# A change to a kernel

A Trainium2 kernel in Tile. Each change is traced through the code before it is run; then its result is given, and at the end why.

## The inputs

From the reference program:

~~~python
D_MODEL = 2048
BATCH = 1
SEQ = 512
DEPTH = 1
CONV_WIDTH = 3
CONV_GROUPS = 8
D_CONV = D_MODEL // 2
HGRN_HEADS = 8
HGRN_DK = 128
HGRN_DV = (D_MODEL // 2) // HGRN_HEADS
D_HGRN_K = HGRN_HEADS * HGRN_DK
D_HGRN_V = HGRN_HEADS * HGRN_DV
CHUNK = 64
D_FF = ((8 * D_MODEL // 3 + 255) // 256) * 256
N_MOD = 6
EPS = 1e-6
SPLITS = (D_CONV, D_CONV, D_CONV, D_HGRN_K, D_HGRN_K, D_HGRN_V, D_HGRN_V, D_MODEL, D_MODEL)
D_IN = sum(SPLITS)
kernel_name = "hybrid_conv_hgrn2_gated_merge_block"
_drawn_inputs = setup_inputs
def setup_inputs(seed: int = 0) -> dict:
    key = jax.random.key(seed)
    ks = jax.random.split(key, 20)
    def nrm(k, shape, fan_in):
        return jax.random.normal(k, shape, jnp.float32) * (fan_in ** -0.5)
    def gain(k, shape):
        return 1.0 + 0.02 * jax.random.normal(k, shape, jnp.float32)
    return {
        "x": jax.random.normal(ks[0], (BATCH, SEQ, D_MODEL), jnp.float32),
        "c": jax.random.normal(ks[1], (BATCH, D_MODEL), jnp.float32),
        "w_ada": nrm(ks[2], (DEPTH, D_MODEL, N_MOD * D_MODEL), D_MODEL) * 0.5,
        "b_ada": 0.02 * jax.random.normal(ks[3], (DEPTH, N_MOD * D_MODEL), jnp.float32),
        "norm_mix_g": gain(ks[4], (DEPTH, D_MODEL)),
        "w_in": nrm(ks[5], (DEPTH, D_MODEL, D_IN), D_MODEL),
        "conv_w": nrm(ks[6], (DEPTH, CONV_WIDTH, D_CONV), CONV_WIDTH),
        "lb_param": jax.random.normal(ks[7], (DEPTH + 1, D_HGRN_K), jnp.float32),
        "gnorm_g": gain(ks[8], (DEPTH, HGRN_DV)),
        "w_conv_out": nrm(ks[9], (DEPTH, D_CONV, D_MODEL), D_CONV),
        "w_hgrn_out": nrm(ks[10], (DEPTH, D_HGRN_V, D_MODEL), D_HGRN_V),
        "w_o": nrm(ks[11], (DEPTH, D_MODEL, D_MODEL), D_MODEL),
        "norm_ffn_g": gain(ks[12], (DEPTH, D_MODEL)),
        "w_ffn_gate": nrm(ks[13], (DEPTH, D_MODEL, D_FF), D_MODEL),
        "w_ffn_up": nrm(ks[14], (DEPTH, D_MODEL, D_FF), D_MODEL),
        "w_ffn_down": nrm(ks[15], (DEPTH, D_FF, D_MODEL), D_FF),
        "norm_final_g": gain(ks[16], (D_MODEL,)),
    }
def setup_inputs(seed=0):
    import zlib
    import numpy as np
    out = dict(_drawn_inputs(seed))
    spreads = {}
    factors = {'norm_mix_g': 7.437,
     'lb_param': 21.726,
     'gnorm_g': 200.0,
     'norm_ffn_g': 64.0,
     'norm_final_g': 24.111}
    for name, (base, spread) in spreads.items():
        noise = np.random.default_rng([zlib.crc32(name.encode()), seed]).standard_normal(out[name].shape)
        drawn = base * np.exp(spread * noise) if base else spread * noise
        out[name] = __import__('jax').numpy.asarray(drawn.astype(out[name].dtype))
    for name, factor in factors.items():
        out[name] = (out[name] * factor).astype(out[name].dtype)
    return out
~~~

## The kernel

This version passes the check below. Parts that the changes do not touch are left out, as marked.

~~~python
from contextlib import ExitStack
import concourse.bass as bass
import concourse.tile as tile
from concourse import mybir
from concourse._compat import with_exitstack
F32 = mybir.dt.float32
F32R = mybir.dt.float32r
U32 = mybir.dt.uint32
AF = mybir.ActivationFunctionType
ALU = mybir.AluOpType
P = 128
T = 512
D = 2048
KC = 16
EPS = 1e-6
LEVELS = (32, 16, 8, 4, 2, 1)
NLV = len(LEVELS) + 1
LOOK = 2
ULOOK = 2
MODS_RATE = 0.8
NS = 7
EARLY = 3
HCB = 5
COL_C = 0
COL_B = 16
COL_GM = 112
COL_GF = 128
COL_GL = 144
COL_GN = 160
COL_LB = 161
COL_CW = 177
NCOL = 201
GUARD_T = 2.0 ** -32
GUARD_A = 2.0 ** 64 - 2.0 ** 40
GUARD_C = -64.0 * 0.6931471805599453 / GUARD_A
@with_exitstack
def hybrid_block_kernel(ctx: ExitStack, tc: tile.TileContext, xt, cols, wam, war, wst, win, wco, who, wo, wg, wu, wd,
                        cf, out):
    nc = tc.nc
    cnt = [0]
    def nm(s):
        cnt[0] += 1
        return f"{s}{cnt[0]}"
    pp = ctx.enter_context(tc.tile_pool(name="persist", bufs=1, reuse_waits="tile"))
    xpool = ctx.enter_context(tc.tile_pool(name="xact", bufs=8, reuse_waits="tile"))
    s1 = ctx.enter_context(ExitStack())
    r1 = ctx.enter_context(ExitStack())
    cp = r1.enter_context(tc.tile_pool(name="const", bufs=1, side="right", reuse_waits="tile"))
    wmp = r1.enter_context(tc.tile_pool(name="wmod", bufs=2, side="right", reuse_waits="tile"))
    wp = s1.enter_context(tc.tile_pool(name="wts", bufs=3, reuse_waits="tile"))
    bpool = s1.enter_context(tc.tile_pool(name="actb", bufs=5, reuse_waits="tile"))
    opool = r1.enter_context(tc.tile_pool(name="acto", bufs=8, side="right", reuse_waits="tile"))
    hpool = s1.enter_context(tc.tile_pool(name="acth", bufs=16, reuse_waits="tile"))
    pools = {"x": xpool, "b": bpool, "o": opool, "h": hpool}
    def psum_pools(stack, *kinds):
        return [stack.enter_context(tc.tile_pool(name=f"{k}ps{nm('')}", bufs=n, space=bass.MemoryType.PSUM, reuse_waits="tile"))
                for k, n in kinds]
# ... lines 58 to 60 left out
    def act(dt=F32, shape=(P, 2, T), g="b"):
        return pools[g].tile(list(shape), dt, tag="act" + g, name=nm(g))
    def aux(shape=(P, T)):
        return psp["aux"].tile(list(shape), F32, tag="aux", name=nm("x"))
    def mmt(shape=(P, 2, T)):
        return psp["mm"].tile(list(shape), F32, tag="mm", name=nm("m"))
    V, S, G, TE = nc.vector, nc.scalar, nc.gpsimd, nc.tensor
    cfs = cp.tile([P, 640 + 64 * NLV], F32, name="cfs")
    ones = pp.tile([P, P], F32, name="ones")
    col = pp.tile([P, NCOL], F32, name="col")
# ... lines 71 to 76 left out
    csil = cp.tile([P, KC], F32, name="csil")
    modc = pp.tile([P, 96], F32, name="modc")
    lbc = cp.tile([P, 64], F32, name="lbc")
    smat = cp.tile([P, 2, 4, P], F32, name="smat")
    epsc = pp.tile([P, 1], F32, name="epsc")
    rt = pp.tile([P, T], F32, name="rt")
    accs = pp.tile([P, T], F32, name="accs")
    rowt = rt
    G.memset(epsc, EPS)
    def flat(t):
        return t.rearrange("p a b -> p (a b)")
    wlist = []
    wstate = {"dma": 0, "prep": 0, "use": 0, "raw": {}, "hl": {}}
    def w_dma():
        i = wstate["dma"]
        if i >= len(wlist):
            return
        raw = wp.tile([P, 1024], F32, tag="raw", name=nm("wr"))
        nw = wlist[i].shape[-1]
        nc.sync.dma_start(raw[:, 0:nw], wlist[i])
        wstate["raw"][i] = raw
        wstate["dma"] = i + 1
    def w_prep():
# ... lines 100 to 104 left out
        raw = wstate["raw"].pop(i)
        hi = wp.tile([P, 4, 256], F32R, tag="hi", name=nm("wh"))
        lo = wp.tile([P, 4, 256], F32R, tag="lo", name=nm("wl"))
# ... lines 108 to 112 left out
    def next_w(look=LOOK):
        i = wstate["use"]
        while wstate["prep"] <= min(i + look, len(wlist) - 1):
            w_prep()
        while wstate["dma"] <= min(i + look + 1, len(wlist) - 1):
            w_dma()
        wstate["use"] = i + 1
        return wstate["hl"].pop(i)
    background = []
    slow = {"gen": None, "rate": 0.0, "credit": 0.0}
    def slow_step(k=None):
        slow["credit"] += slow["rate"]
        while slow["gen"] is not None and (slow["credit"] >= 1.0 or k == "all"):
            slow["credit"] -= 1.0
            try:
                next(slow["gen"])
            except StopIteration:
                slow["gen"] = None
    def bg(n=1):
        slow_step()
        for _ in range(n):
            while background:
                try:
                    next(background[0])
                    break
                except StopIteration:
                    background.pop(0)
    def drain():
        while background:
            bg()
    def split(src, g="b"):
        hi, lo = act(F32R, g=g), act(F32R, g=g)
        S.copy(flat(hi), flat(src))
        V.tensor_tensor(flat(lo), flat(src), flat(hi).bitcast(F32), op=ALU.subtract)
        return hi, lo
    def kslice(pairs, kc):
        hi, lo = pairs[kc // 2]
        return hi[:, kc % 2, :], lo[:, kc % 2, :]
    ALL = slice(0, T)
    HALF = (slice(0, T // 2), slice(T // 2, T))
    def mm3(ps, w, kc, n, a, first, last, tok=ALL):
        hi, lo = w
        ah, al = a[0][:, tok], a[1][:, tok]
        wh = hi[:, kc, n * P:(n + 1) * P]
        wl = lo[:, kc, n * P:(n + 1) * P]
        TE.matmul(ps, wh, ah, start=first, stop=False)
        TE.matmul(ps, wh, al, start=False, stop=False)
        TE.matmul(ps, wl, ah, start=False, stop=last)
    def proj(pairs, nkq, k0=0, nbg=1):
        ps = mmt()
        for kq in range(nkq):
            w = next_w()
            for kc in range(4):
                a = kslice(pairs, k0 + kq * 4 + kc)
                for n in range(2):
                    mm3(ps[:, n, :], w, kc, n, a, kq == 0 and kc == 0, kq == nkq - 1 and kc == 3)
            bg(nbg)
        return ps
    def proj_tok(pairs, tok, hook):
        ps = mmt()
        for kq in range(4):
            w = next_w()
            for kc in range(4):
                a = kslice(pairs, kq * 4 + kc)
                for n in range(2):
                    mm3(ps[:, n, tok], w, kc, n, a, kq == 0 and kc == 0, kq == 3 and kc == 3, tok)
            hook()
        return ps
    def rstd(ps, n, t, tok=ALL):
        S.activation(t[:, tok], ps, AF.Sqrt, bias=epsc, scale=1.0 / n)
        V.reciprocal(t[:, tok], t[:, tok])
        return t
    def bc2(a):
        return a.unsqueeze(1).to_broadcast([P, 2, T])
    def winblk(j):
        return [win[j, kq] for kq in range(4)]
# ... lines 189 to 212 left out
        sq = act()
# ... lines 214 to 223 left out
    def mods_mm(n):
        aps = aux()
        for kq in range(4):
            wt = act(g="o")
            nc.sync.dma_start(flat(wt), wam[n, kq])
            wv = flat(wt).rearrange("p (k n) -> p k n", k=4)
            for k in range(4):
                TE.matmul(aps[32 * k:32 * k + 32, 0:256], c32v[:, kq * 4 + k, :], wv[:, k, :],
                          start=(kq == 0), stop=(kq == 3), skip_group_check=True)
        arow = smat[:, n % 2, 0:2, :].rearrange("p a b -> p (a b)")
        S.copy(arow, aps[:, 0:256])
        return arow
    def mods_h(n, arow):
# ... lines 237 to 239 left out
        scol = cp.tile([P, 6], F32, name=nm("scol"), tag="scol", bufs=3)
# ... lines 241 to 259 left out
        for i, ps in enumerate((pq, pf, pg)):
# ... lines 261 to 266 left out
    V.tensor_tensor(lt, col[:, COL_LB:COL_LB + 8], col[:, COL_LB + 8:COL_LB + 16], op=ALU.max)
    V.tensor_tensor(lbc[:, 8:16], col[:, COL_LB:COL_LB + 8], lt, op=ALU.subtract)
    V.tensor_tensor(lbc[:, 16:24], col[:, COL_LB + 8:COL_LB + 16], lt, op=ALU.subtract)
    S.activation(lbc[:, 8:24], lbc[:, 8:24], AF.Exp)
    V.tensor_tensor(lbc[:, 24:32], lbc[:, 8:16], lbc[:, 16:24], op=ALU.add)
# ... lines 272 to 276 left out
    def vproj():
        ps = mmt((P, 4, 256))
        for kq in range(4):
            hi, lo = next_w()
            for kc in range(4):
                ah, al = kslice(h, kq * 4 + kc)
                f, l = kq == 0 and kc == 0, kq == 3 and kc == 3
                for t in range(4):
                    ts_ = slice(t * P, (t + 1) * P)
                    TE.matmul(ps[:, t, :], ah[:, ts_], hi[:, kc, :], start=f and t % 2 == 0, stop=False, skip_group_check=True)
                    TE.matmul(ps[:, t, :], al[:, ts_], hi[:, kc, :], start=False, stop=False, skip_group_check=True)
                    TE.matmul(ps[:, t, :], ah[:, ts_], lo[:, kc, :], start=False, stop=l, skip_group_check=True)
            bg()
        return ps
    def evac_qfg(hp, pq, pf, pg):
        E = act(g="x")
        S.activation(flat(E), flat(pf), AF.Exp, scale=-1.0)
        q = act(g="x")
        S.activation(flat(q), flat(pq), AF.Silu)
        sg = act(g="x")
        S.activation(flat(sg), flat(pg), AF.Silu)
        return q, E, sg
    def evac_v(ps):
        v = act(F32, (P, 4, 256), g="x")
        S.copy(flat(v), flat(ps))
        return v
    o_t = []
    def core(hp, q, E, sg, v):
# ... lines 305 to 310 left out
        for e in range(2):
            hd = 2 * hp + e
            V.tensor_scalar(f[:, e, :], f[:, e, :], olb[:, hd:hd + 1], lbv[:, hd:hd + 1], op0=ALU.mult, op1=ALU.add)
        a = act()
        V.tensor_scalar(flat(a), flat(f), GUARD_T, GUARD_A, op0=ALU.is_lt, op1=ALU.mult)
        lf = act()
        V.scalar_tensor_tensor(flat(lf), flat(a), 1.0, flat(f), op0=ALU.add, op1=ALU.mult)
        S.activation(flat(lf), flat(lf), AF.Ln)
        V.scalar_tensor_tensor(flat(lf), flat(a), GUARD_C, flat(lf), op0=ALU.mult, op1=ALU.add)
# ... lines 320 to 322 left out
        L = act(g="x")
# ... lines 324 to 326 left out
        for li in range(0, NLV, 2):
            xs = []
            for lv in range(li, min(li + 2, NLV)):
                if lv == NLV - 1:
                    xs.append((k, q))
                    continue
                m = LEVELS[lv]
                nb = 1024 // (2 * m)
                X = act()
# ... lines 336 to 338 left out
                qv = flat(q).rearrange("p (b j) -> p b j", j=2 * m)
                ref = Lv[:, :, m - 1:m].to_broadcast([P, nb, m])
                V.tensor_tensor(Xv[:, :, 0:m], ref, Lv[:, :, 0:m], op=ALU.subtract)
                V.tensor_tensor(Xv[:, :, m:2 * m], Lv[:, :, m:2 * m], ref, op=ALU.subtract)
                S.activation(flat(X), flat(X), AF.Exp)
                V.tensor_tensor(Xv[:, :, 0:m], Xv[:, :, 0:m], kv[:, :, 0:m], op=ALU.mult)
                V.tensor_tensor(Xv[:, :, m:2 * m], Xv[:, :, m:2 * m], qv[:, :, m:2 * m], op=ALU.mult)
                xs.append((X, X))
                yield
            for e in range(2):
                sp = aux((P, 2, 4, 64))
                for i, (xa, xb) in enumerate(xs):
                    for c in range(8):
                        pr = 64 * (c % 2)
                        tt = slice(c * 64, c * 64 + 64)
                        TE.matmul(sp[pr:pr + 64, i, c // 2, :], xa[:, e, tt], xb[:, e, tt], start=True, stop=True,
                                  skip_group_check=True)
                for i in range(len(xs)):
                    for pr in (0, 64):
                        V.copy_predicated(smat[pr:pr + 64, e, :, pr:pr + 64],
                                          cms[pr:pr + 64, li + i, :].unsqueeze(1).to_broadcast([64, 4, 64]),
                                          sp[pr:pr + 64, i, :, :])
                yield
        EA = act(g="x")
        S.activation(flat(EA), flat(L), AF.Exp)
        EB = act(g="x")
        Lc = flat(L).rearrange("p (c j) -> p c j", j=64)
        EBc = flat(EB).rearrange("p (c j) -> p c j", j=64)
        V.tensor_tensor(EBc, Lc[:, :, 63:64].to_broadcast([P, 16, 64]), Lc, op=ALU.subtract)
        S.activation(flat(EB), flat(EB), AF.Exp)
        gl = cp.tile([P, 24], F32, name=nm("gl"), tag="gl", bufs=2)
# ... lines 370 to 374 left out
        V.tensor_tensor(flat(EA), flat(EA), flat(q), op=ALU.mult)
        V.tensor_tensor(flat(EB), flat(EB), flat(k), op=ALU.mult)
        yield
        for e in range(2):
            sp = aux((P, 4, 64))
            for c in range(4):
                TE.matmul(sp[0:64, c, :], EB[:, e, c * 128:c * 128 + 64], EA[:, e, c * 128 + 64:c * 128 + 128],
                          start=True, stop=True, skip_group_check=True)
            S.copy(smat[0:64, e, :, 64:128], sp[0:64, :, :])
        yield
        EBd = flat(EB).rearrange("p (c z j) -> p c z j", z=2, j=64)
        V.tensor_tensor(EAd[:, :, 1, :], EAd[:, :, 1, :], glv[:, :, 0:1].to_broadcast([P, 8, 64]), op=ALU.mult)
        V.tensor_tensor(EBd[:, :, 0, :], EBd[:, :, 0, :], glv[:, :, 1:2].to_broadcast([P, 8, 64]), op=ALU.mult)
        yield
        kT = act(F32, (P, 2, 3, P))
        st = act(F32, (P, 2, 3, P))
        for e in range(2):
            tp = aux((P, 3, P))
            for c in range(3):
                TE.transpose(tp[:, c, :], EB[:, e, c * P:(c + 1) * P], ident)
            S.copy(kT[:, e, :, :], tp)
        yield
        for e in range(2):
            kvp = aux((P, 3, P))
            for c in range(3):
                TE.matmul(kvp[:, c, :], kT[:, e, c, :], v[:, c, e * P:(e + 1) * P], start=True, stop=True)
            V.tensor_copy(st[:, e, 0, :], kvp[:, 0, :])
            for c in (1, 2):
# ... lines 403 to 406 left out
        for e in range(2):
            op = aux((P, 4, P))
            for c in range(4):
                TE.matmul(op[:, c, :], v[:, c, e * P:(e + 1) * P], smat[:, e, c, :], start=True, stop=(c == 0))
                if c:
                    TE.matmul(op[:, c, :], st[:, e, c - 1, :], EA[:, e, c * P:(c + 1) * P], start=False, stop=True)
            V.tensor_copy(ot[:, e, :], op.rearrange("p c j -> p (c j)"))
            yield
        sq = act(g="x")
        S.activation(flat(sq), flat(ot), AF.Square)
        rr = act()
        for e in range(2):
            mp = aux()
            TE.matmul(mp, ones, sq[:, e, :], start=True, stop=True)
            r = rstd(mp, P, rr[:, e, :])
            V.scalar_tensor_tensor(ot[:, e, :], ot[:, e, :], col[:, COL_GN:COL_GN + 1], r, op0=ALU.mult, op1=ALU.mult)
            yield
        V.tensor_tensor(flat(ot), flat(ot), flat(sg), op=ALU.mult)
        o_t[hp] = split(ot, "o")
        yield
    u_dram = [nc.dram_tensor(f"u_scratch_{j}", (P, 2, T), F32).ap() for j in range(4)]
    def conv(j):
        ps = proj(h, 4)
        ac = act()
        S.copy(flat(ac), flat(ps))
        ps = proj(h, 4)
        V.tensor_tensor(flat(ac), flat(ac), flat(ps), op=ALU.mult)
        y = act()
        for e in range(2):
            cw = [col[:, COL_CW + 8 * t + 2 * j + e:COL_CW + 8 * t + 2 * j + e + 1] for t in range(3)]
            V.tensor_scalar(y[:, e, :], ac[:, e, :], cw[2], None, op0=ALU.mult)
            for t in (1, 0):
                d = 2 - t
                V.scalar_tensor_tensor(y[:, e, d:T], ac[:, e, 0:T - d], cw[t], y[:, e, d:T], op0=ALU.mult, op1=ALU.add)
        ps = proj(h, 4)
        V.tensor_tensor(flat(y), flat(y), flat(ps), op=ALU.mult)
        nc.sync.dma_start(u_dram[j], y)
    def mods():
        for md in range(4):
            for b in range(4):
                acc = act(F32, (P, T))
                for s in range(8):
                    wt = wmp.tile([P, 2, T], F32, tag="wm", name=nm("wm"))
                    nc.sync.dma_start(flat(wt), war[md * 4 + b, s])
                    for z in range(2):
                        kc = 2 * s + z
                        sc = csil[:, kc:kc + 1]
                        if kc == 0:
                            V.tensor_scalar(acc, wt[:, z, :], sc, None, op0=ALU.mult)
                        else:
                            V.scalar_tensor_tensor(acc, wt[:, z, :], sc, acc, op0=ALU.mult, op1=ALU.add)
                    yield
                rp = aux()
                TE.matmul(rp[32 * b:32 * b + 32, :], ones[:, 0:32], acc, start=True, stop=True)
                S.copy(rowt[32 * b:32 * b + 32, :], rp[32 * b:32 * b + 32, :])
            tp = aux((P, 4, P))
            for j in range(4):
                TE.transpose(tp[:, j, :], rowt[:, j * P:(j + 1) * P], ident)
            c0 = 32 + 16 * md
            V.tensor_tensor(modc[:, c0:c0 + 16].rearrange("p (b j) -> p b j", j=4),
                            tp.rearrange("p j (b r) -> p b j r", r=32)[:, :, :, 0],
                            col[:, COL_B + c0:COL_B + c0 + 16].rearrange("p (b j) -> p b j", j=4), op=ALU.add)
        V.tensor_scalar(modc[:, 64:80], modc[:, 64:80], 1.0, None, op0=ALU.add)
        V.tensor_tensor(modc[:, 64:80], modc[:, 64:80], col[:, COL_GF:COL_GF + 16], op=ALU.mult)
    slow["gen"] = mods()
    slow["rate"] = MODS_RATE
    for hp in range(4):
        o_t.append(None)
        if hp:
            pq = proj(h, 4)
# ... lines 477 to 480 left out
        drain()
        background.append(core(hp, *qeg, v))
        conv(hp)
    m_t = []
    for j in range(8):
        ps = proj(h, 4, nbg=2)
        m = act(g="x")
        S.activation(flat(m), flat(ps), AF.Sigmoid)
        m_t.append(m)
    for j in range(8):
        ps = proj(o_t, 2)
        V.tensor_tensor(flat(m_t[j]), flat(m_t[j]), flat(ps), op=ALU.mult)
    u = []
    for j in range(4):
        y = act()
        nc.sync.dma_start(y, u_dram[j])
        u.append(split(y, "o"))
    mg = [None] * 8
    for j in range(8):
        ps = proj(h, 4)
# ... lines 501 to 505 left out
        ps = proj(u, 2)
        V.tensor_tensor(flat(sa), flat(sa), flat(ps), op=ALU.mult)
        V.tensor_tensor(flat(m_t[j]), flat(m_t[j]), flat(sa), op=ALU.add)
        if j == 7:
            mg[j] = split(m_t[j], "h")
    def evac_x1(j, ps, gcol, tok, stats, sqa):
        xp = x1[j]
        for e in range(2):
            n = gcol + 2 * j + e
            V.scalar_tensor_tensor(xp[:, e, tok], ps[:, e, tok], modc[:, n:n + 1], xp[:, e, tok], op0=ALU.mult, op1=ALU.add)
        if not stats:
            return None
        sq = sqa()
        S.activation(sq[:, :, tok], xp[:, :, tok], AF.Square)
        if j == 0:
            V.tensor_tensor(accs[:, tok], sq[:, 0, tok], sq[:, 1, tok], op=ALU.add)
        elif j < 7:
            for e in range(2):
                V.tensor_tensor(accs[:, tok], accs[:, tok], sq[:, e, tok], op=ALU.add)
        return sq
    def stats_begin(m, tok):
        TE.matmul(m, ones, accs[:, tok], start=True, stop=False)
        return m
    def stats_fin(m, sq, tok):
        for n in range(2):
            TE.matmul(m, ones, sq[:, n, tok], start=False, stop=(n == 1))
        return rstd(m, D, rt, tok)
    slow_step("all")
    r1.close()
    H = T // 2
    r2 = ctx.enter_context(ExitStack())
    wr2 = r2.enter_context(tc.tile_pool(name="wraw2", bufs=3, side="right", reuse_waits="tile"))
    r3 = ctx.enter_context(ExitStack())
    sap = r3.enter_context(tc.tile_pool(name="sacta", bufs=16, side="right", reuse_waits="tile"))
    ulist = []
    def upass(t, hpair, kinds):
        ulist.extend((t[hpair, kq], u, kinds[2 * kq + u]) for kq in range(4) for u in range(2))
    CLK = "C" * 8
    STK = "S" * NS + "C" * (8 - NS)
# ... lines 545 to 548 left out
    for i, (t, p) in enumerate(passes[EARLY:]):
        upass(t, p, STK)
        if t is wg and p % 2 == 0 and p:
            ulist.extend((wd[j, p // 2 - 1], u, "D") for j in range(8) for u in range(2))
    ulist.extend((wd[j, 10], u, "D" if 2 * j + u < 3 else "T") for j in range(8) for u in range(2))
    us = {"dma": 0, "prep": 0, "use": 0, "raw": {}, "hl": {}, "pool": None, "after": ()}
    def u_dma():
        i = us["dma"]
        src = ulist[i][0]
        raw = wr2.tile([P, 2, 4, P], F32, tag="raw", name=nm("ur"))
        nc.sync.dma_start(raw, src.rearrange("p (u b n) -> p u b n", u=2, b=4))
        us["raw"][i] = us["raw"][i + 1] = raw
        us["dma"] = i + 2
    sa = [[sap.tile([P, 2, H], F32R, tag="sa", name=nm("sa")) for _ in range(2)] for _ in range(8)]
    sb = []
    pend = []
    def pstep():
        while pend:
            try:
                next(pend[0])
                return
            except StopIteration:
                pend.pop(0)
    def pdrain():
        while pend:
            pstep()
    def a21(j):
        k = 2 * (NS - 1 - j)
        t = sb[NS - 1 - k // 8][k // 4 % 2]
        return t[:, 1 + k % 4, :], t[:, 2 + k % 4, :]
    def aop(j, e, half):
        if half == 0:
            t, i = sa[j], e
        elif j >= NS:
            t, i = sb[j], e
        elif e == 0:
            return a21(j)
        else:
            t, i = sb[j], 0
        return t[0][:, i, :], t[1][:, i, :]
    def h2_direct(j, half, temp):
        tok = HALF[half]
        y = temp()
        V.tensor_tensor(y[:, :, tok], x1[j][:, :, tok], rt[:, tok].unsqueeze(1).to_broadcast([P, 2, H]), op=ALU.mult)
        for e in range(2):
            n = 2 * j + e
            if j % 2:
                V.tensor_scalar(y[:, e, tok], y[:, e, tok], modc[:, 64 + n:65 + n], modc[:, 48 + n:49 + n],
                                op0=ALU.mult, op1=ALU.add)
            else:
                S.activation(y[:, e, tok], y[:, e, tok], AF.Identity, bias=modc[:, 48 + n:49 + n],
                             scale=modc[:, 64 + n:65 + n])
        if half == 0 or j >= NS:
            hi, lo = (sa if half == 0 else sb)[j]
            S.copy(hi, y[:, :, tok])
            V.tensor_tensor(lo, y[:, :, tok], hi.bitcast(F32), op=ALU.subtract)
        else:
            for e in range(2):
                hi, lo = aop(j, e, 1)
                S.copy(hi, y[:, e, tok])
                V.tensor_tensor(lo, y[:, e, tok], hi.bitcast(F32), op=ALU.subtract)
    def stats_a(sq):
        yield
        stats_fin(stats_begin(aux()[:, HALF[0]], HALF[0]), sq, HALF[0])
        for j in range(8):
            h2_direct(j, 0, act)
            yield
    x1 = []
    for j in range(8):
        xp = act(g="x")
        nc.sync.dma_start(xp, xt[j])
        x1.append(xp)
        if j < 6:
            evac_x1(j, proj(mg, 4), 32, ALL, True, act)
    for i, tok in enumerate(HALF):
        for j in (6, 7):
            ps = proj_tok(mg, tok, pstep)
            if j == 7 and i == 1:
                break
            sq = evac_x1(j, ps, 32, tok, True, act)
        if i == 0:
            pend.append(stats_a(sq))
            for _ in range(3):
                u_dma()
    psB = ps
    pdrain()
    s1.close()
    s2 = ctx.enter_context(ExitStack())
    wp2 = s2.enter_context(tc.tile_pool(name="wts2", bufs=3, reuse_waits="tile"))
    hcp = s2.enter_context(tc.tile_pool(name="hc", bufs=HCB, reuse_waits="tile"))
    tmp = s2.enter_context(tc.tile_pool(name="evt", bufs=2, reuse_waits="tile"))
    s2s = s2.enter_context(ExitStack())
    sbp = s2s.enter_context(tc.tile_pool(name="sactb", bufs=2 * NS, reuse_waits="tile"))
    clp = s2s.enter_context(tc.tile_pool(name="sactc", bufs=2 * (8 - NS), reuse_waits="tile")) if NS < 8 else None
    for j in range(8):
        sb.append([sbp.tile([P, 5, H], F32R, tag="sb", name=nm("sb")) if j < NS else
                   clp.tile([P, 2, H], F32R, tag="sc", name=nm("sc")) for _ in range(2)])
    def hc(dt=F32, shape=(P, 2, T)):
        return hcp.tile(list(shape), dt, tag="hc", name=nm("hc"))
    def u_prep():
        i = us["prep"]
        while us["dma"] <= i:
            u_dma()
        _, u, kind = ulist[i]
        raw = us["raw"].pop(i)[:, u, :, :]
        pool = us["pool"] if kind == "T" else wp2
        shp = [P, 4, P] if kind == "T" else [P, 7, P]
        hi = pool.tile(shp, F32R, tag="hi", name=nm("uh"))
        lo = pool.tile(shp, F32R, tag="lo", name=nm("ul"))
        if kind == "S":
            S.copy(hi[:, 0:3, :], raw[:, 1:4, :])
            sm = wp2.tile([P, 4, P], F32, tag="sm", name=nm("us"), bufs=2)
            V.tensor_tensor(sm[:, 0:2, :], raw[:, 1:3, :], raw[:, 0:1, :].to_broadcast([P, 2, P]), op=ALU.subtract)
            V.tensor_tensor(sm[:, 2, :], sm[:, 1, :], raw[:, 1, :], op=ALU.add)
            V.tensor_tensor(sm[:, 3, :], raw[:, 3, :], sm[:, 2, :], op=ALU.subtract)
            S.copy(hi[:, 3:7, :], sm)
            V.tensor_tensor(lo[:, 0:3, :], raw[:, 1:4, :], hi[:, 0:3, :].bitcast(F32), op=ALU.subtract)
            V.tensor_tensor(lo[:, 3:7, :], sm, hi[:, 3:7, :].bitcast(F32), op=ALU.subtract)
        else:
            with ExitStack() as order:
                for ins in us["after"]:
                    order.enter_context(tc.issue_after(ins.ins))
                S.copy(hi[:, 0:4, :], raw)
                V.tensor_tensor(lo[:, 0:4, :], raw, hi[:, 0:4, :].bitcast(F32), op=ALU.subtract)
        us["hl"][i] = (hi, lo)
        us["prep"] = i + 1
    def next_u():
        i = us["use"]
        for k in range(i, min(i + ULOOK + 1, len(ulist))):
            if ulist[k][2] == "T" and us["pool"] is None:
                break
            if us["prep"] <= k:
                u_prep()
        while us["dma"] <= min(i + ULOOK + 3, len(ulist) - 2):
            u_dma()
        us["use"] = i + 1
        return us["hl"].pop(i)
    def m3(ps, wh, wl, ah, al, first, last):
        TE.matmul(ps, wh, ah, start=first, stop=False, skip_group_check=True)
        TE.matmul(ps, wh, al, start=False, stop=False, skip_group_check=True)
        TE.matmul(ps, wl, ah, start=False, stop=last, skip_group_check=True)
    def h2_sums(j):
        y = hc(F32, (P, 4, H))
        hi, lo = aop(j, 0, 1)
        V.tensor_tensor(y[:, 0:2, :], sa[j][0].bitcast(F32), sa[j][1].bitcast(F32), op=ALU.add)
        V.tensor_tensor(y[:, 2, :], sb[j][0][:, 0, :].bitcast(F32), sb[j][1][:, 0, :].bitcast(F32), op=ALU.add)
        V.tensor_tensor(y[:, 3, :], hi.bitcast(F32), lo.bitcast(F32), op=ALU.add)
        yield
        sf = hc(F32, (P, 4, H))
        V.scalar_tensor_tensor(sf[:, 0, :], y[:, 3, :], -1.0, y[:, 2, :], op0=ALU.mult, op1=ALU.subtract)
        V.scalar_tensor_tensor(sf[:, 1, :], sf[:, 0, :], -1.0, y[:, 0, :], op0=ALU.mult, op1=ALU.subtract)
        V.tensor_tensor(sf[:, 2, :], y[:, 0, :], y[:, 3, :], op=ALU.subtract)
        V.tensor_tensor(sf[:, 3, :], y[:, 1, :], sf[:, 1, :], op=ALU.subtract)
        yield
        S.copy(sb[j][0][:, 1:5, :], sf)
        V.tensor_tensor(sb[j][1][:, 1:5, :], sf, sb[j][0][:, 1:5, :].bitcast(F32), op=ALU.subtract)
    def cl_unit(w, j, half, o0, o1, first, last):
        hi, lo = w
        for e in range(2):
            ah, al = aop(j, e, half)
            for o, b in ((o0, 1 + 2 * e), (o1, 2 * e)):
                m3(o, hi[:, b, :], lo[:, b, :], ah, al, first and e == 0, last and e == 1)
    def cl_pass(half):
        ps = mmt()
        for j in range(8):
            w = next_u()
            cl_unit(w, j, half, ps[:, 0, HALF[half]], ps[:, 1, HALF[half]], j == 0, j == 7)
            pstep()
        return ps
    PROD = ((0, 0, 0), (1, 1, 2), (2, 4, 5), (3, 5, 4), (4, 2, 6), (5, 3, 3), (6, 6, 1))
    def st_pass():
        ps = psp["st"].tile([P, 8, H], F32, tag="st", name=nm("st"))
        for j in range(8):
            w = next_u()
            if j < NS:
                hi, lo = w
                for o, a_, b_ in PROD:
                    t, i = (sa[j], a_) if a_ < 2 else (sb[j], a_ - 2)
                    m3(ps[:, o, :], hi[:, b_, :], lo[:, b_, :], t[0][:, i, :], t[1][:, i, :],
                       j == 0 and o % 2 == 0, j == 7)
            else:
                cl_unit(w, j, 0, ps[:, 1, :], ps[:, 6, :], False, j == 7)
                cl_unit(w, j, 1, ps[:, 4, :], ps[:, 7, :], False, j == 7)
            pstep()
        pdrain()
        return ps
    def st_evac(ps, c):
        m1 = tmp.tile([P, H], F32, tag="m1", name=nm("e"))
        u3 = tmp.tile([P, H], F32, tag="u3", name=nm("e"))
        S.copy(m1, ps[:, 0, :])
        V.tensor_tensor(c[:, :, 0:H], ps[:, 1:3, :], m1.unsqueeze(1).to_broadcast([P, 2, H]), op=ALU.add)
        yield
        V.tensor_tensor(u3, ps[:, 3, :], c[:, 1, 0:H], op=ALU.add)
        V.tensor_tensor(c[:, 1, 0:H], ps[:, 5, :], c[:, 1, 0:H], op=ALU.add)
        yield
        V.tensor_tensor(c[:, :, H:T], ps[:, 4:6, :], u3.unsqueeze(1).to_broadcast([P, 2, H]), op=ALU.add)
        yield
        V.tensor_tensor(c[:, 1, 0:H], ps[:, 6, :], c[:, 1, 0:H], op=ALU.add)
        if NS < 8:
            V.tensor_tensor(c[:, 1, H:T], ps[:, 7, :], c[:, 1, H:T], op=ALU.add)
        yield
    hid = {}
    def gate_evac(p, ps, c):
        yield from st_evac(ps, c)
        S.activation(flat(c), flat(c), AF.Silu)
        yield
    def up_evac(p, ps, cg):
        c = hc()
        yield from st_evac(ps, c)
        V.tensor_tensor(flat(c), flat(c), flat(cg), op=ALU.mult)
        yield
        yield from hid_split(p, c)
    def up_last(p, ps, cg):
        c = hc()
        hi, lo = hc(F32R), hc(F32R)
        hid[p] = (hi, lo)
        def fin(tok):
            V.tensor_tensor(c[:, :, tok], c[:, :, tok], cg[:, :, tok], op=ALU.mult)
            return (S.copy(hi[:, :, tok], c[:, :, tok]),
                    V.tensor_tensor(lo[:, :, tok], c[:, :, tok], hi[:, :, tok].bitcast(F32), op=ALU.subtract))
        m1 = tmp.tile([P, H], F32, tag="m1", name=nm("e"))
        u3 = tmp.tile([P, H], F32, tag="u3", name=nm("e"))
        S.copy(m1, ps[:, 0, :])
        V.tensor_tensor(c[:, :, 0:H], ps[:, 1:3, :], m1.unsqueeze(1).to_broadcast([P, 2, H]), op=ALU.add)
        V.tensor_tensor(u3, ps[:, 3, :], c[:, 1, 0:H], op=ALU.add)
        V.tensor_tensor(c[:, 1, 0:H], ps[:, 5, :], c[:, 1, 0:H], op=ALU.add)
        V.tensor_tensor(c[:, 1, 0:H], ps[:, 6, :], c[:, 1, 0:H], op=ALU.add)
        us["after"] = fin(HALF[0])
        V.tensor_tensor(c[:, :, H:T], ps[:, 4:6, :], u3.unsqueeze(1).to_broadcast([P, 2, H]), op=ALU.add)
        if NS < 8:
            V.tensor_tensor(c[:, 1, H:T], ps[:, 7, :], c[:, 1, H:T], op=ALU.add)
        fin(HALF[1])
        yield
    def hid_split(p, c):
        hi, lo = hc(F32R), hc(F32R)
        S.copy(flat(hi), flat(c))
        yield
        V.tensor_tensor(flat(lo), flat(c), flat(hi).bitcast(F32), op=ALU.subtract)
        hid[p] = (hi, lo)
        yield
    def down(hd, ps):
        for u in range(2):
            hi, lo = next_u()
            hv = hi.rearrange("p a b -> p (a b)")[:, 0:512].rearrange("p (k n) -> p k n", k=2)
            lv = lo.rearrange("p a b -> p (a b)")[:, 0:512].rearrange("p (k n) -> p k n", k=2)
            for k in range(2):
                for n in range(2):
                    ns = slice(n * P, (n + 1) * P)
                    m3(ps[:, n, :], hv[:, k, ns], lv[:, k, ns], hd[u][0][:, k, :], hd[u][1][:, k, :],
                       u == 0 and k == 0, u == 1 and k == 1)
            pstep()
    def ev_x1(j, ps):
        evac_x1(j, ps, 80, ALL, False, None)
        yield
    def stats_b():
        sqB = evac_x1(7, psB, 32, HALF[1], True, hc)
        stats_fin(stats_begin(aux()[:, HALF[1]], HALF[1]), sqB, HALF[1])
        yield
        for j in range(8):
            h2_direct(j, 1, hc)
            yield
            yield
    def sums(js):
        for j in js:
            yield from h2_sums(j)
            yield
    pend.append(stats_b())
    cgs = {}
    for half in range(2):
        tok = HALF[half]
        for t, p in passes[:EARLY]:
            ps = cl_pass(half)
            if t is wg:
                if half == 0:
                    cgs[p] = hc()
                S.activation(cgs[p][:, :, tok], ps[:, :, tok], AF.Silu)
            else:
                V.tensor_tensor(cgs[p][:, :, tok], cgs[p][:, :, tok], ps[:, :, tok], op=ALU.mult)
                if half == 1:
                    pend.append(hid_split(p, cgs.pop(p)))
        pdrain()
        if half == 0:
            pend.append(sums(range(NS - 2)))
    pend.append(sums(range(NS - 2, NS)))
    ps1.close()
    ps2 = ctx.enter_context(ExitStack())
    psp["st"] = ps2.enter_context(tc.tile_pool(name="stps", bufs=2, space=bass.MemoryType.PSUM, reuse_waits="tile"))
    for t, p in passes[EARLY:]:
        ps = st_pass()
        if t is wg:
            cgs[p] = hc()
            pend.append(gate_evac(p, ps, cgs[p]))
        else:
            pend.append((up_last if p == 21 else up_evac)(p, ps, cgs.pop(p)))
        if t is wg and p % 2 == 0 and p:
            hd = [hid.pop(p - 2), hid.pop(p - 1)]
            for j in range(8):
                if j % 2 == 0:
                    dps = psp["st"].tile([P, 4, T], F32, tag="st", name=nm("st"))
                pj = dps[:, 2 * (j % 2):2 * (j % 2) + 2, :]
                down(hd, pj)
                pend.append(ev_x1(j, pj))
            pdrain()
    pdrain()
    hd = [hid.pop(20), hid.pop(21)]
    s2s.close()
    r3.close()
    us["pool"] = ctx.enter_context(tc.tile_pool(name="tailw", bufs=16, reuse_waits="tile"))
    obp = ctx.enter_context(tc.tile_pool(name="tailo", bufs=3, reuse_waits="tile"))
    def sq_t():
        return obp.tile([P, 2, T], F32, tag="sq", name=nm("sq"))
    def out_half(j):
        return obp.tile([P, 2, H], F32, tag="ob", name=nm("ob"), bufs=16)
    ws = []
    def tail_w(j, u):
        while len(ws) <= 2 * j + u:
            ws.append(next_u())
        return ws[2 * j + u]
    def tail_mm(ps, j, u, tok):
        hi, lo = tail_w(j, u)
        hv = hi[:, 0:4, :].rearrange("p a b -> p (a b)").rearrange("p (k n) -> p k n", k=2)
        lv = lo[:, 0:4, :].rearrange("p a b -> p (a b)").rearrange("p (k n) -> p k n", k=2)
        for k in range(2):
            for n in range(2):
                ns = slice(n * P, (n + 1) * P)
                m3(ps[:, n, tok], hv[:, k, ns], lv[:, k, ns], hd[u][0][:, k, tok], hd[u][1][:, k, tok],
                   u == 0 and k == 0, u == 1 and k == 1)
    st = psp["st"].tile([P, 4, T], F32, tag="st", name=nm("st"))
    for u in range(2):
        for j in range(2):
            tail_mm(st[:, 2 * j:2 * j + 2, :], j, u, HALF[0])
    ps2.close()
    psp["aux"], psp["mm"] = psum_pools(ctx, ("aux", 2), ("mm", 3))
    for tok in HALF:
        outs = []
        for j in range(8):
            if tok is HALF[0] and j < 2:
                ps = st[:, 2 * j:2 * j + 2, :]
            else:
                ps = mmt()
                for u in range(2):
                    tail_mm(ps, j, u, tok)
            if j == 7:
                m = stats_begin(aux()[:, tok], tok)
            sq = evac_x1(j, ps, 80, tok, True, sq_t)
            ob = out_half(j)
            outs.append(ob)
            for e in range(2):
                n = 2 * j + e
                S.activation(ob[:, e, :], x1[j][:, e, tok], AF.Copy, scale=col[:, COL_GL + n:COL_GL + n + 1])
        stats_fin(m, sq, tok)
        for j in range(8):
            V.tensor_tensor(outs[j], outs[j], rt[:, tok].unsqueeze(1).to_broadcast([P, 2, H]), op=ALU.mult)
            nc.sync.dma_start(out[j][:, :, tok], outs[j])
def _layout(inputs):
    import numpy as np
    def colm(v):
        return np.asarray(v).reshape(-1, P).T
    def wtile(w, n=256, k=4):
        K, N = w.shape
        r = w.reshape(K // (P * k), k, P, N // n, n).transpose(3, 0, 2, 1, 4)
        return np.ascontiguousarray(r).reshape(N // n, K // (P * k), P, k * n)
    g = {k: np.asarray(v) for k, v in inputs.items()}
    x = g["x"][0]
    a = {}
    a["xt"] = np.ascontiguousarray(x.T.reshape(8, 2, P, T).transpose(0, 2, 1, 3))
    a["cols"] = np.ascontiguousarray(np.concatenate(
        [colm(g["c"]), colm(g["b_ada"][0]), colm(g["norm_mix_g"][0]), colm(g["norm_ffn_g"][0]),
         colm(g["norm_final_g"]), colm(g["gnorm_g"][0]), colm(g["lb_param"][0]), colm(g["lb_param"][1]),
         colm(g["conv_w"][0])], axis=1))
    wa = g["w_ada"][0]
    sc = wa[:, D:2 * D].reshape(D, KC, P)
    sh = wa[:, 0:D].reshape(D, KC, P)
    a["wam"] = wtile(np.concatenate([sc, sh], axis=2).reshape(D, 2 * D))
    a["war"] = wtile(wa[:, 2 * D:], n=T, k=2)
    wi = g["w_in"][0].reshape(KC, P, 44, 256)
    a["wst"] = np.ascontiguousarray(wi[:, :, [12, 16, 24]]).reshape(KC, P, 768)
    a["win"] = wtile(g["w_in"][0])
    a["wco"] = wtile(g["w_conv_out"][0])
    a["who"] = wtile(g["w_hgrn_out"][0])
    a["wo"] = wtile(g["w_o"][0])
    for nm_, w in (("wg", g["w_ffn_gate"][0]), ("wu", g["w_ffn_up"][0])):
        r = w.reshape(4, 2, 2, P, 22, 2, P)
        q = np.empty((22, 4, P, 2, 4, P), np.float32)
        for b, (e, n) in enumerate(((0, 1), (0, 0), (1, 1), (1, 0))):
            q[:, :, :, :, b, :] = r[:, :, e, :, :, n, :].transpose(3, 0, 2, 1, 4)
        a[nm_] = q.reshape(22, 4, P, 1024)
    a["wd"] = wtile(g["w_ffn_down"][0])
    cf = np.zeros((P, 768 + 64 * NLV), np.float32)
    cf[:, 0:128] = 1.0
    cf[:, 128:256] = np.eye(P)
    cf[:, 256:768] = (np.arange(T) % 64 != 0).astype(np.float32)[None]
    s = (np.arange(P) % 64)[:, None]
    t = np.arange(64)[None]
    for i, m in enumerate(LEVELS):
        cf[:, 768 + 64 * i:832 + 64 * i] = (s // (2 * m) == t // (2 * m)) & (s % (2 * m) < m) & (t % (2 * m) >= m)
    cf[:, 768 + 64 * (NLV - 1):] = s == t
    a["cf"] = cf
    return a
def kernel(**inputs):
    import numpy as _np
    import concourse.bacc as _bacc
    import concourse.tile as _tile
    from concourse import mybir as _mybir
    from concourse.bass_utils import run_bass_kernel_spmd as _run
    nc = _bacc.Bacc("TRN2", target_bir_lowering=False, num_devices=1)
    arrays, args = {}, []
    for name, a in _layout(inputs).items():
        a = _np.ascontiguousarray(a)
        arrays[f"in_{name}_dram"] = a
        args.append(nc.dram_tensor(f"in_{name}_dram", a.shape, _mybir.dt.from_np(a.dtype), kind="ExternalInput").ap())
    args.append(nc.dram_tensor("out_0_dram", (8, P, 2, T), F32, kind="ExternalOutput").ap())
    with _tile.TileContext(nc) as tc:
        hybrid_block_kernel(tc, *args)
    r = _run(nc, [arrays], core_ids=[0])
# ... lines 964 to 966 left out
~~~

## The check

Each version is built for the chip and then run in the instruction-level simulator with its race detector on. The run must end, and the outputs must be finite and agree with the reference within bounds. A version can fail by a data race, a semaphore race, a deadlock, NaN or inf, wrong values, a read of memory that it has not written, or a refusal by the build. The simulator fills memory that was never written with NaN and refuses most reads of bytes that still belong to an earlier tile. Tile gives a tile its slot at its first write; tiles of one tag take their slots in the order in which the code first writes them, while other ready work may be reordered; a deadlock over slots is found when the kernel is built.

## Change 1, to the kernel above

~~~diff
--- before.py
+++ after.py
@@ -666,7 +666,7 @@
             V.tensor_tensor(lo[:, 3:7, :], sm, hi[:, 3:7, :].bitcast(F32), op=ALU.subtract)
         else:
             with ExitStack() as order:
-                for ins in us["after"]:
+                for ins in us["after"] if i >= len(ulist) - 12 else ():
                     order.enter_context(tc.issue_after(ins.ins))
                 S.copy(hi[:, 0:4, :], raw)
                 V.tensor_tensor(lo[:, 0:4, :], raw, hi[:, 0:4, :].bitcast(F32), op=ALU.subtract)
@@ -686,7 +686,7 @@
     def m3(ps, wh, wl, ah, al, first, last):
         TE.matmul(ps, wh, ah, start=first, stop=False, skip_group_check=True)
         TE.matmul(ps, wh, al, start=False, stop=False, skip_group_check=True)
-        TE.matmul(ps, wl, ah, start=False, stop=last, skip_group_check=True)
+        return TE.matmul(ps, wl, ah, start=False, stop=last, skip_group_check=True)
     def h2_sums(j):
         y = hc(F32, (P, 4, H))
         hi, lo = aop(j, 0, 1)
@@ -774,10 +774,13 @@
         V.tensor_tensor(c[:, 1, 0:H], ps[:, 5, :], c[:, 1, 0:H], op=ALU.add)
         V.tensor_tensor(c[:, 1, 0:H], ps[:, 6, :], c[:, 1, 0:H], op=ALU.add)
         us["after"] = fin(HALF[0])
-        V.tensor_tensor(c[:, :, H:T], ps[:, 4:6, :], u3.unsqueeze(1).to_broadcast([P, 2, H]), op=ALU.add)
-        if NS < 8:
-            V.tensor_tensor(c[:, 1, H:T], ps[:, 7, :], c[:, 1, H:T], op=ALU.add)
-        fin(HALF[1])
+        with ExitStack() as order:
+            for ins in us["after"]:
+                order.enter_context(tc.issue_after(ins.ins))
+            V.tensor_tensor(c[:, :, H:T], ps[:, 4:6, :], u3.unsqueeze(1).to_broadcast([P, 2, H]), op=ALU.add)
+            if NS < 8:
+                V.tensor_tensor(c[:, 1, H:T], ps[:, 7, :], c[:, 1, H:T], op=ALU.add)
+            fin(HALF[1])
         yield
     def hid_split(p, c):
         hi, lo = hc(F32R), hc(F32R)
@@ -871,14 +874,21 @@
         for k in range(2):
             for n in range(2):
                 ns = slice(n * P, (n + 1) * P)
-                m3(ps[:, n, tok], hv[:, k, ns], lv[:, k, ns], hd[u][0][:, k, tok], hd[u][1][:, k, tok],
-                   u == 0 and k == 0, u == 1 and k == 1)
+                ins = m3(ps[:, n, tok], hv[:, k, ns], lv[:, k, ns], hd[u][0][:, k, tok], hd[u][1][:, k, tok],
+                         u == 0 and k == 0, u == 1 and k == 1)
+        return ins
     st = psp["st"].tile([P, 4, T], F32, tag="st", name=nm("st"))
     for u in range(2):
         for j in range(2):
             tail_mm(st[:, 2 * j:2 * j + 2, :], j, u, HALF[0])
     ps2.close()
     psp["aux"], psp["mm"] = psum_pools(ctx, ("aux", 2), ("mm", 3))
+    def emit_out(m, sq, outs, tok):
+        stats_fin(m, sq, tok)
+        for j in range(8):
+            V.tensor_tensor(outs[j], outs[j], rt[:, tok].unsqueeze(1).to_broadcast([P, 2, H]), op=ALU.mult)
+            nc.sync.dma_start(out[j][:, :, tok], outs[j])
+    done = None
     for tok in HALF:
         outs = []
         for j in range(8):
@@ -887,7 +897,10 @@
             else:
                 ps = mmt()
                 for u in range(2):
-                    tail_mm(ps, j, u, tok)
+                    ins = tail_mm(ps, j, u, tok)
+            if j == 0 and done is not None:
+                with tc.issue_after(ins.ins):
+                    emit_out(*done)
             if j == 7:
                 m = stats_begin(aux()[:, tok], tok)
             sq = evac_x1(j, ps, 80, tok, True, sq_t)
@@ -896,10 +909,8 @@
             for e in range(2):
                 n = 2 * j + e
                 S.activation(ob[:, e, :], x1[j][:, e, tok], AF.Copy, scale=col[:, COL_GL + n:COL_GL + n + 1])
-        stats_fin(m, sq, tok)
-        for j in range(8):
-            V.tensor_tensor(outs[j], outs[j], rt[:, tok].unsqueeze(1).to_broadcast([P, 2, H]), op=ALU.mult)
-            nc.sync.dma_start(out[j][:, :, tok], outs[j])
+        done = (m, sq, outs, tok)
+    emit_out(*done)
 def _layout(inputs):
     import numpy as np
     def colm(v):
~~~

### Trace

1. The hunks in order.
- `u_prep`: the `us["after"]` ordering applies only to units with `i >= len(ulist) - 12`; ScalarE and VectorE order for tags `hi`, `lo`.
- `m3` returns its last matmul.
- `up_last`: the second-half adds and `fin(HALF[1])` are put under `issue_after` of the two instructions of `fin(HALF[0])`; tiles `c`, `hi`, `lo`, PSUM `ps`.
- `tail_mm` returns the last matmul.
- New `emit_out`: `stats_fin`, the `rt` multiply and the output DMA. For half 0 it is traced at `j == 0` of half 1, behind that tile's last matmul. It touches `m` (tag `aux`, 2 bufs), `sq` (tag `sq`, 3 bufs), `outs` (tag `ob`, 16 bufs), `rt` and `out`.

2. Hunk 1, which units are affected. The last 16 entries of `ulist` are `wd[j, 10]`, offsets 0 to 15 from L-16, with kind "D" for offsets 0, 1, 2 and "T" for 3 to 15. With `ULOOK = 2`, the final `next_u()` of the last `st_pass` uses L-17 and prepares up to L-15, so offsets 0 and 1 are traced while `us["after"]` is still `()`. `up_last` runs in the closing `pdrain()` and sets it. The first `tail_w(0, 0)` then prepares offset 2. The order `(0,0), (1,0)` pulls `ws[0]`, then `ws[1]`, `ws[2]`, preparing offsets 3 and 4. Before the change offsets 2 to 15 carried the edge; now offsets 4 to 15 do. Offsets 2 and 3 lose it.

3. Did the removed edges protect data? The freed instructions read `raw` and write their own `hi`, `lo`; `fin(HALF[0])` touches `c`, `cg` and the `hc` tiles. No tile is common to both.
Can an earlier start make a slot cycle? Offset 2 takes a `wp2` slot: 3 bufs hold L-17, offset 0 and offset 1, so it needs L-17's release, which follows matmuls of the last `st_pass`. Those depend on nothing in `up_last`. Offset 3 writes `tailw`, opened after `s2s.close()` and `r3.close()`; the last readers of `sa`, `sb`, `sc` are the same matmuls. If such a copy stands ahead of `fin` on ScalarE, it waits only for TensorE work and its `raw` DMA, and neither needs `fin`. The chain ends.

4. Hunk 3. `us["after"]` is (ScalarE copy into `hi[:, :, 0:256]`, VectorE subtract into `lo[:, :, 0:256]`). Inside the block the VectorE instructions are the add into `c[:, :, H:T]`, the `ps[:, 7, :]` add (`NS = 7 < 8`), the multiply by `cg` and the subtract; they get an edge to the VectorE subtract. The ScalarE copy of half 1 gets an edge to the ScalarE copy of half 0. Every target was traced earlier than its follower, so the edges point backwards in program order and close no cycle. `fin(HALF[1])` does not reassign `us["after"]`. Operands and values are untouched: `u3` is written before the block by `V.tensor_tensor(u3, ps[:, 3, :], c[:, 1, 0:H], ...)`.

5. Hunks 2 and 4, the name `ins`. Is `.ins` available on a matmul's return value? It is used the same way on the values returned by `S.copy` and `V.tensor_tensor`; `TE.matmul` is another instruction builder on an engine object. The Trainium skill does not say what a builder returns, so this stays a small build risk. Is `ins` bound when read? The read needs `done is not None`, so `tok` is `HALF[1]`; `tok is HALF[0] and j < 2` is false, the `else` branch runs, and `ins` is the last matmul of `tail_mm(ps, 0, 1, HALF[1])`.

6. The moved reads, by name. `done = (m, sq, outs, tok)` is captured after `j = 7` of half 0. `outs = []` at the top of half 1 rebinds the name to a new list, and the tuple keeps the old eight tiles. `emit_out` has its own `tok`, columns 0:256, so `rt[:, 0:256]` and `out[j][:, :, 0:256]` match. `m` is `aux()[:, 0:256]`, written by `stats_begin`; `sq[:, n, 0:256]` is written by the Square at `j = 7`. `rstd` writes `rt[:, 0:256]` before the multiplies read it. The final `emit_out(*done)` after the loop covers 256:512, so both halves reach `out`.

7. Is the accumulation group in `m` broken by the interleaving? TensorE now runs `stats_begin` (`start=True, stop=False`), then 24 matmuls of half 1, `j = 0` (2 u x 2 k x 2 n x 3), then the two `stats_fin` matmuls with `start=False`. The Trainium skill, page "PSUM — Partial Sum Buffer", states that a first matmul clears the written-bits only of the bank holding its output, and warns that a second such matmul in the same bank turns an add into an overwrite silently. The interleaved `start=True` matmuls write `ps[:, n, 256:512]` of a `[128, 2, 512]` fp32 `mm` tile, one bank per `n`. `m` lies in a `[128, 512]` `aux` tile, one bank, in another pool: 2 + 3 x 2 = 8 banks, disjoint. The bits of `m` survive. A foreign group inside this one is also not new in kind: the group is opened at `j == 7` and held across `evac_x1`.

8. `accs`. `stats_begin` reads `accs[:, 0:256]`; half 1 writes `accs[:, 256:512]`, and only after `emit_out` in program order. `stats_fin` reads `sq`, not `accs`. Nothing is overwritten early.

9. Slots, tag `mm`. Allocations: half 0 `j = 2..7` are tiles 1 to 6, half 1 `j = 0` is tile 7. With 3 bufs, tile 7 needs one of tiles 4 to 6 released, each freed by its two `scalar_tensor_tensor` in `evac_x1`, traced before `emit_out`. The new edge makes `stats_fin` follow tile 7's matmuls; does tile 7 need anything from `emit_out`? It reads `ws[0]`, `ws[1]` (all 16 prepared by the end of half 0; 13 "T" units in 16 bufs) and `hd` columns 256:512, from `hid_split` for `hid[20]` and from `fin(HALF[1])` for `hid[21]`. None comes from `emit_out`.

10. Slots, the other tags. `sq`: the tile of `j = 7` now lives until `stats_fin`, which precedes half 1's first `sq_t()` write in program order; half 1 `j = 0, 1` use the other two slots, and `j = 2` can take it after two matmuls that wait on no later tile. `ob`: 8 + 8 = 16 tiles in 16 bufs, no reuse. `aux`: one tile per half, 2 bufs. No shape or buffer count grows.

11. Neighbours on the engines. `issue_after(ins.ins)` binds only TensorE instructions of the block, the two `stats_fin` matmuls. The Sqrt on ScalarE waits for them, and the reciprocal and eight multiplies on VectorE wait for the Sqrt. Behind them in program order stand half 1's evacuations; TensorE does not need these for tile 8, which can take the slot of tile 5 or 6, freed by half 0's evacuations. The DMAs write disjoint column ranges of `out`, each after its multiply on `outs[j]`.

12. Weighing. No data edge was removed, the added edges all point to earlier instructions, and no slot wait loops back. The riskiest new access is the pair of `start=False` matmuls into `m` after a foreign group; `psum_pools(ctx, ("aux", 2), ("mm", 3))` closes it by giving `m` its own bank. What remains possible is a build refusal over `ins.ins` on a matmul, then a scheduling deadlock. The forecast is that this version passes.

Verdict before the run: it passes the check (chance of passing: 88 in 100).

### Result

The version deadlocked.

~~~text
DeadlockException: Deadlock detected!
Tile ur3353_25808 (needed by I-25809, InstDMACopy from kernel.py::559) is waiting for a slot of tag 'raw' of pool 'wraw2' (bufs=3); all of that tag's slots are held by ur3325_25641, ur3336_25715, ur3341_25749.
Tile hc3328_25669 (needed by I-25679, InstTensorTensor from kernel.py::768) is waiting for a slot of tag 'hc' of pool 'hc' (bufs=5); all of that tag's slots are held by hc3288_25343, hc3289_25344, hc3297_25414, hc3326_25667, hc3327_25668.
If the tiles on a line above must be live at the same time, raise bufs= for their tag or give some of them another tag.
  line 972, in kernel: with _tile.TileContext(nc) as tc:
~~~

## Trying a fix

The message's second line is the root. Line 768 is the subtract into `lo` in `up_last`'s `fin`. The five `hc` slots hold `hid[20]`'s pair (hc3288, hc3289), needed by the tail, then `cg` (hc3297), `c` (hc3326) and `hi` (hc3327); hc3328, `lo`, is a sixth tile. Only `cg` can be freed, by the half-1 multiply. Previously that multiply could precede the half-0 subtract. Change 1's `for ins in us["after"]` puts it and its adds behind that subtract, closing a cycle. The first line follows: ur3325 holds offsets 4 and 5, whose copies also wait behind the subtract. The VectorE edge must therefore target the half-0 multiply, which needs no new slot; this keeps the half order without a sixth buffer.

~~~diff
--- before.py
+++ after.py
@@ -764,6 +764,6 @@
         hid[p] = (hi, lo)
         def fin(tok):
-            V.tensor_tensor(c[:, :, tok], c[:, :, tok], cg[:, :, tok], op=ALU.mult)
-            return (S.copy(hi[:, :, tok], c[:, :, tok]),
+            return (V.tensor_tensor(c[:, :, tok], c[:, :, tok], cg[:, :, tok], op=ALU.mult),
+                    S.copy(hi[:, :, tok], c[:, :, tok]),
                     V.tensor_tensor(lo[:, :, tok], c[:, :, tok], hi[:, :, tok].bitcast(F32), op=ALU.subtract))
         m1 = tmp.tile([P, H], F32, tag="m1", name=nm("e"))
@@ -774,7 +774,8 @@
         V.tensor_tensor(c[:, 1, 0:H], ps[:, 5, :], c[:, 1, 0:H], op=ALU.add)
         V.tensor_tensor(c[:, 1, 0:H], ps[:, 6, :], c[:, 1, 0:H], op=ALU.add)
-        us["after"] = fin(HALF[0])
+        early = fin(HALF[0])
+        us["after"] = early[1:]
         with ExitStack() as order:
-            for ins in us["after"]:
+            for ins in early[:2]:
                 order.enter_context(tc.issue_after(ins.ins))
             V.tensor_tensor(c[:, :, H:T], ps[:, 4:6, :], u3.unsqueeze(1).to_broadcast([P, 2, H]), op=ALU.add)
~~~

The half-0 multiply reads only `c` and `cg`, so the half-1 adds and multiply can follow it, release `cg` and give `lo` its slot. The half-0 subtract then runs, offsets 4 and 5 are copied, and ur3325 is freed. No buffer or operand changes, and `us["after"]` keeps its two instructions. The remaining risk is a later wait in the delayed `emit_out`, which the first deadlock would have hidden; its slot counts appear sufficient. Chance of passing: 88 in 100.

The patched version passed the check.

The run confirms that moving the edge ends the deadlock; it tested the hunks only together, and the patched version was not run on a chip. The patch cures the fault and gives up the VectorE order of half 1 behind the half-0 subtract, so "this keeps the half order" holds only in part: with five slots the half-0 subtract waits for the half-1 multiply, which frees `cg`. "whose copies also wait behind the subtract": they wait behind `fin`'s ScalarE copy; only their subtracts wait there. "must" is too strong: giving `lo` another tag, which the message offers, would also take the sixth tile off `hc` where memory has room.

## Why change 1 failed

By the check and the message, a tile waits at its first write while every slot of its tag is held. When only one instruction's run can still free a slot, neither it nor anything that it depends on may be ordered behind that write. The limit here comes from `HCB = 5`. The passing kernel had the same shortage; what protected it was that no edge kept the second half's adds and multiply from being ordered ahead of the stalled write.

On a chip. The build stops while the instructions are being ordered, so no program exists and nothing reaches a chip.

The trace in hindsight. Step 4 went wrong: "Every target was traced earlier than its follower, so the edges point backwards in program order and close no cycle." It assumed that program order was itself runnable, and never counted tag `hc`; step 10, on "the other tags", skipped it too. Step 12's "no slot wait loops back" is false for the same reason. Step 5's risk over `ins.ins` did not occur: the first run already reached scheduling, and the patched version passed.

To carry over. When a change adds `issue_after` edges, count the live tiles of each tag at the target instruction's first write against `bufs`. If the target needs a slot that only a later-traced instruction releases, ordering that instruction, or one that it depends on, behind the target closes a cycle.
